# A change to a kernel

A Trainium2 kernel in Tile for eight cores. Each change is traced through the code before it is run; then its result is given, and at the end why.

## The inputs

From the reference program:

~~~python
D_MODEL = 2048
BATCH = 1
SEQ = 256
DEPTH = 2
GRID_W = 64
CTX_LEN = 256
HEAD_DIM = 128
BLOCK = 128
ROPE_THETA = 10000.0
EPS = 1e-6
NEG_INF = -1e30
A_HEADS = 8
A_KV_HEADS = 2
A_GROUP = A_HEADS // A_KV_HEADS
WINDOW = 128
A_WIDTH = A_HEADS * HEAD_DIM
A_KV = A_KV_HEADS * HEAD_DIM
B_WIDTH = 1024
HYENA_ORDER = 2
HYENA_BANDS = 16
HYENA_EMB = 1 + 2 * HYENA_BANDS
HYENA_HID = 64
SHORT_CONV = 3
DECAY_TARGET = 1e-2
DECAY_MAX = abs(math.log(DECAY_TARGET)) / 0.3
DECAY_MIN = abs(math.log(DECAY_TARGET)) / 1.5
C_HEADS = 8
C_KV_HEADS = 2
C_GROUP = C_HEADS // C_KV_HEADS
C_WIDTH = C_HEADS * HEAD_DIM
C_KV = C_KV_HEADS * HEAD_DIM
M_HEADS = 8
Q_LORA = 512
KV_LORA = 256
NOPE_DIM = 128
ROPE_DIM = 64
V_DIM = 128
QK_DIM = NOPE_DIM + ROPE_DIM
M_WIDTH = M_HEADS * V_DIM
BRANCH = A_WIDTH + B_WIDTH
EVEN_SPLIT = (A_WIDTH, A_KV, A_KV, 3 * B_WIDTH, BRANCH)
ODD_SPLIT = (C_WIDTH, C_KV, C_KV, Q_LORA, KV_LORA, ROPE_DIM, BRANCH)
EVEN_IN = sum(EVEN_SPLIT)
~~~

The reference program's inputs, by name, type and shape, before any split over the cores:

~~~text
x: bfloat16 [1, 256, 2048]
c: bfloat16 [1, 2048]
ctx: bfloat16 [1, 256, 2048]
c_ctx: bfloat16 [2048]
ada_w: bfloat16 [2, 2048, 6144]
ada_b: bfloat16 [2, 6144]
norm_g: bfloat16 [2, 2048]
w_out: bfloat16 [2, 2048, 2048]
ev_w_in: bfloat16 [1, 2048, 6656]
ev_qn_g: bfloat16 [1, 128]
ev_kn_g: bfloat16 [1, 128]
ev_sink: bfloat16 [1, 8]
ev_conv_w: bfloat16 [1, 3, 3072]
ev_conv_b: bfloat16 [1, 3072]
hy_w1: bfloat16 [1, 33, 64]
hy_b1: bfloat16 [1, 64]
hy_f1: bfloat16 [1, 64]
hy_w2: bfloat16 [1, 64, 64]
hy_b2: bfloat16 [1, 64]
hy_f2: bfloat16 [1, 64]
hy_w3: bfloat16 [1, 64, 4096]
hy_bias: bfloat16 [1, 2, 1024]
od_w_in: bfloat16 [1, 2048, 4416]
od_qn_g: bfloat16 [1, 128]
od_kn_g: bfloat16 [1, 128]
od_cq_g: bfloat16 [1, 512]
od_ckv_g: bfloat16 [1, 256]
od_wuq: bfloat16 [1, 512, 1536]
od_wukv: bfloat16 [1, 256, 2048]
od_mq_g: bfloat16 [1, 192]
od_mk_g: bfloat16 [1, 192]
~~~

## The kernel

This version passes the check below. Parts that the changes do not touch are left out, as marked.

~~~python
import math
import numpy as np
import ml_dtypes
import concourse.bass as bass
from concourse import mybir
BF = mybir.dt.bfloat16
F32 = mybir.dt.float32
FR = mybir.dt.float32r
ALU = mybir.AluOpType
ACT = mybir.ActivationFunctionType
AX = mybir.AxisListType
CB = ("core_a", "core_b", "hbm")
# ... lines 13 to 22 left out
def _tables():
    t = {}
    def rope(n_rot):
        pos = np.arange(L)
        row, col = (pos // 64).astype(np.float32), (pos % 64).astype(np.float32)
        nf = n_rot // 4
        inv = (10000.0 ** (-np.arange(nf, dtype=np.float32) / nf)).astype(np.float32)
        ang = np.concatenate([row[:, None] * inv, col[:, None] * inv], -1).astype(np.float32)
        c, s = np.cos(ang).T, np.sin(ang).T
        return np.stack([np.concatenate([c, c], 0), np.concatenate([s, s], 0)], 1).astype(np.float32)
# ... lines 33 to 38 left out
    def perm(n):
# ... lines 40 to 74 left out
def kernel(tc, ins, outs):
    nc = tc.nc
    V, S, P, T, DQ = nc.vector, nc.scalar, nc.gpsimd, nc.tensor, nc.sync
    pid = nc.partition_id()
    tabs = {k: nc.inline_tensor(v, name="tab_" + k) for k, v in _tables().items()}
    ds = bass.ds
    import contextlib
    es = contextlib.ExitStack()
    with es:
        cp = es.enter_context(tc.sbuf_pool(name="cp", bufs=1))
        wp = es.enter_context(tc.sbuf_pool(name="wp", bufs=1))
# ... lines 86 to 94 left out
        up = es.enter_context(tc.psum_pool(name="up", bufs=1))
        mp = es.enter_context(tc.psum_pool(name="mp", bufs=2))
        def acc(shape=(128, 512), dt=F32):
            return accp.tile(list(shape), dt, name="acc", tag="acc")
        def misc(shape=(128, 512), dt=F32):
            return mp.tile(list(shape), dt, name="misc", tag="misc")
        def mm(out, lhsT, rhs, start, stop):
            T.matmul(out, lhsT, rhs, start=start, stop=stop)
        def tmp(shape, dt, tag, bufs=None):
            return phase[1].tile(list(shape), dt, name=tag, tag=tag, bufs=bufs)
        I32 = mybir.dt.int32
        def rsqrt(dst, src, scale, n, p=128, its=2):
            x = tmp((128, n), F32, f"rsx{n}", 2)[0:p]
            V.tensor_scalar(x, src, scale, EPS, op0=ALU.mult, op1=ALU.add)
            i = tmp((128, n), I32, f"rsi{n}", 2)[0:p]
            V.tensor_scalar(i, x.bitcast(I32), 1, None, op0=ALU.logical_shift_right)
            V.tensor_scalar(dst.bitcast(I32), i, -1.0, float(0x5F3759DF), op0=ALU.mult, op1=ALU.add)
            V.tensor_scalar(x, x, -0.5, None, op0=ALU.mult)
            a = tmp((128, n), F32, f"rsa{n}", 2)[0:p]
            for _ in range(its):
                V.tensor_tensor(a, dst, x, op=ALU.mult)
                V.tensor_tensor(a, a, dst, op=ALU.mult)
                V.scalar_tensor_tensor(dst, a, 1.5, dst, op0=ALU.add, op1=ALU.mult)
        def gathers(items):
            with tc.collective(replica_groups=G8, shared_outs=[d for d, _ in items], sems=len(items)) as cc:
                for i, (d, s) in enumerate(items):
# ... lines 121 to 126 stand in the diff
            DQ.dma_start(out=dst[0:1, 0, 0:2], in_=src[0:1, 0, 0:2])
        hv = cp.tile([4, 64], BF, name="hv")
        for i, k in enumerate(("hy_b1", "hy_f1", "hy_b2", "hy_f2")):
            S.dma_start(out=hv[i:i + 1, :], in_=ins[k][:, :])
        hw2 = tmp((64, 64), BF, "hw2")
        S.dma_start(out=hw2[:], in_=ins["hy_w2"][0])
        zf = tmp((33, 256), F32, "zf")
        S.dma_start(out=zf[:], in_=tabs["zfeat"][:, :])
        hw1 = tmp((33, 64), BF, "hw1")
        S.dma_start(out=hw1[:], in_=ins["hy_w1"][0])
        xo = tmp((128, 4, 256), BF, "xo")
        for s, nm in enumerate(("x", "ctx")):
            DQ.dma_start(out=xo[:, 2 * s:2 * s + 2, :], in_=ins[nm][0].rearrange("(a p) n -> p a n", p=128)[:, :, ds(pid * 256, 256)])
        ident = cp.tile([128, 128], F32, name="ident")
        DQ.dma_start(out=ident[:], in_=tabs["ident"][:, :])
        adaw = {}
        def load_ada(l, part, hold=False):
            w = wp.tile([128, 16, 256], BF, name=f"ada{l}{part}", tag="ada", bufs=2)
            if hold:
# ... lines 146 to 155 stand in the diff
        va = cp.tile([8, 256], BF, name="va")
# ... lines 157 to 164 stand in the diff
            rows[name] = (r, n)
            DQ.dma_start(out=vb[r:r + n, 0:w], in_=src)
        wev = ins["ev_w_in"][0].rearrange("(k p) n -> p k n", p=128)
        W0 = {}
        def w4(name, shape=(128, 16, 128)):
            return wp.tile(list(shape), BF, name=name, tag="w4", bufs=6)
        def load_w0(name, off, hold=None):
            w = w4("w0" + name)
            if hold is not None:
                after(w, hold)
            DQ.dma_start(out=w[:], in_=wev[:, :, ds(off, 128)])
            W0[name] = w
        HYO = 1536
        vrow("cw", ins["ev_conv_w"].rearrange("o t (s n) -> (o t s) n", s=3)[:, ds(pid * 128, 128)], 9)
        vrow("cb", ins["ev_conv_b"].rearrange("o (s n) -> (o s) n", s=3)[:, ds(pid * 128, 128)], 3)
        vrow("hb", ins["hy_bias"][0][:, ds(pid * 128, 128)], 2)
        vrow("eq", ins["ev_qn_g"][:, :], 1)
        vrow("ek", ins["ev_kn_g"][:, :], 1)
        load_ada(0, 0, hold=True)
        load_w0("z", pid * 128 + HYO + 2048)
        hw3 = tmp((64, 4, 128), BF, "hw3")
# ... lines 186 to 193 stand in the diff
        vrow("ckv", ins["od_ckv_g"][0].rearrange("(a b) -> a b", b=128), 2)
        vrow("mqn", ins["od_mq_g"][:, 0:128], 1)
        vrow("mkn", ins["od_mk_g"][:, 0:128], 1)
        vrow("mqr", ins["od_mq_g"][:, 128:192], 1, 64)
# ... lines 198 to 244 stand in the diff
            tot = cp.tile([128, 4], F32, name="tot" + name)
            V.tensor_reduce(tot[:], SG[:].rearrange("p r i -> p i r"), axis=AX.X, op=ALU.add)
            r = cp.tile([128, 4], F32, name="rst" + name)
            rsqrt(r[:], tot[:], 1.0 / 2048, 4)
            return r
        def rows_bc(r, n=4, out=None):
            pb = out if out is not None else misc((128, 512))
            for i in range(n):
                dh = tmp((128, 128), BF, "rdh", 4)
                S.activation(dh[:], identb[:], ACT.Copy, scale=r[:, i:i + 1])
                dl = tmp((128, 128), BF, "rdl", 4)
                V.scalar_tensor_tensor(dl[:], identb[:], r[:, i:i + 1], dh[:], op0=ALU.mult, op1=ALU.subtract)
# ... lines 257 to 262 stand in the diff
        S.activation(cs[:], pc[:], ACT.Silu)
# ... lines 264 to 285 stand in the diff
        V.tensor_copy(hvT[:], phv[:])
        hw1f = tmp((33, 64), F32, "hw1f")
# ... lines 288 to 293 stand in the diff
        C3 = TWO_PI - C1 - C2
        MAGIC = 12582912.0
        def sin_layer(ps, bi, fi):
            a = tmp((64, 256), F32, "sina")
            V.tensor_scalar(a[:], ps, hvT[:, bi:bi + 1], hvT[:, fi:fi + 1], op0=ALU.add, op1=ALU.mult)
            n = tmp((64, 256), F32, "sinn")
            V.tensor_scalar(n[:], a[:], 1.0 / TWO_PI, MAGIC, op0=ALU.mult, op1=ALU.add)
            V.tensor_scalar(n[:], n[:], MAGIC, None, op0=ALU.subtract)
            for cc_ in (C1, C2, C3):
                V.scalar_tensor_tensor(a[:], n[:], -cc_, a[:], op0=ALU.mult, op1=ALU.add)
            V.tensor_scalar(a[:], a[:], 3.1415925, -3.1415925, op0=ALU.min, op1=ALU.max)
# ... lines 305 to 354 stand in the diff
            ph = misc((128, 4, 128))
            for h in range(2):
                mm(ph[:], h2h[:, h, c * 128:(c + 1) * 128], hw3[:], h == 0, h == 1)
            hd = tmp((128, 2, 2, 128), F32, "hd", 2)
# ... lines 359 to 367 stand in the diff
        hn = tmp((128, 2, 2, 128), F32, "hn")
        S.copy(hn[:], pn[:])
# ... lines 370 to 391 stand in the diff
        V.tensor_copy(vbT[:], pvb[:])
# ... lines 393 to 417 stand in the diff
            o = tmp((128, 2, 256), F32, f"cv{si}")
            pv = ps[:].rearrange("p (s t) -> p s t", s=2)
            S.activation(o[:], pv, ACT.Identity, scale=taps[1], bias=vec("cb", si))
# ... lines 421 to 433 stand in the diff
                    mm(pu[:, ft], dft[:, c, ft * 128:(ft + 1) * 128], zT[:, c], c == 0, c == 1)
            Y = tmp((128, 4, 2, 128), FR, "Y")
            bc = lambda K: K[:, :, order:order + 1, :].to_broadcast([128, 2, 2, 128])
            m1 = tmp((128, 2, 2, 128), F32, "m1")
            m2 = tmp((128, 2, 2, 128), F32, "m2")
            V.tensor_tensor(m1[:], pu[:, 0:2], bc(KA), op=ALU.mult)
# ... lines 440 to 447 left out
        def lc_inv(Y, zt, order, xm, zname):
            py = misc((128, 2, 256))
            for s in range(2):
                for fc in range(4):
                    mm(py[:, s], Y[:, fc, s, :], idft[:, fc, :], fc == 0, fc == 3)
            zn = tmp((128, 2, 256), F32, zname)
            V.scalar_tensor_tensor(zn[:], zt[:], vec("hb", order), py[:], op0=ALU.mult, op1=ALU.add)
            V.tensor_tensor(zn[:], zn[:], xm, op=ALU.mult)
            return zn
        def tokss(ps, n, d, r_name, its=2):
            sq = tmp((128, 512), FR, "sq")
            S.activation(sq[0:d, 0:n], ps, ACT.Square)
            pss = misc((128, 4, 2))
            for i in range(n // 128):
                mm(pss[:, i, :], sq[0:d, i * 128:(i + 1) * 128], ones1[0:d, 0:2], True, True)
            r = tmp((128, 4), F32, r_name)
            rsqrt(r[:, 0:n // 128], pss[:, 0:n // 128, 0], 1.0 / d, n // 128, its=its)
            return r
        def gained(ps, g, n, d=128):
            o = tmp((128, 512), F32, "hq", 2)
            S.activation(o[0:d, 0:n], ps, ACT.Copy, scale=g)
            return o
        def headnorm(ps, g, n, d=128):
            r = tokss(ps, n, d, "hnr")
            o = gained(ps, g, n, d)
            pb = rows_bc(r, n // 128)
            V.tensor_tensor(o[0:d, 0:n], o[0:d, 0:n], pb[0:d, 0:n], op=ALU.mult)
            return o
        def rope(o, n, tab, pm, d=128):
            pr = misc((128, 512))
            mm(pr[0:d, 0:n], pm, o[0:d, 0:n], True, True)
            m = tmp((128, 256), F32, "ropem")
            V.tensor_tensor(m[0:d, 0:n], pr[0:d, 0:n], tab[:, 1, :], op=ALU.mult)
            m2 = tmp((128, 256), F32, "ropem2")
            V.tensor_tensor(m2[0:d, 0:n], o[0:d, 0:n], tab[:, 0, :], op=ALU.mult)
            V.tensor_tensor(o[0:d, 0:n], m2[0:d, 0:n], m[0:d, 0:n], op=ALU.add)
        def split(dst, src):
            S.copy(dst[0], src)
            V.tensor_tensor(dst[1], src, dst[0], op=ALU.subtract)
        def gate(ps, n=512, tag="gate"):
            th = tmp((128, n), F32, "gth")
            S.activation(th[:, 0:n], ps, ACT.Tanh, scale=0.5)
            g = tmp((128, n), F32, tag)
# ... lines 491 to 546 stand in the diff
            V.tensor_reduce(m[:], ps[:, 0:nk], axis=AX.X, op=ALU.max)
            nm = tmp((128, 1), F32, "sm_nm", 4)
            if snk is not None:
                V.tensor_scalar(nm[:], m[:], nr, snk[:, 1:2], op0=ALU.mult, op1=ALU.min)
            else:
                V.tensor_scalar(nm[:], m[:], nr, None, op0=ALU.mult)
# ... lines 553 to 563 left out
        def av(e, dg, nk, oT, q0, vch):
            pp = misc((128, 512))
            n = nk // 128
            for c in range(n):
                mm(pp[:, c * 128:(c + 1) * 128], e[:, c * 128:(c + 1) * 128], dg[:], True, True)
            pT = tmp((128, 512), BF, "sm_pT", 2)
            V.tensor_copy(pT[:, 0:nk], pp[:, 0:nk])
# ... lines 571 to 581 stand in the diff
                mm(ps[:, 0:256], identb[:], mask[:, qt, :], False, True)
            return nk, softmax(ps, nk, nrq0[:, qt:qt + 1], rq0[:, qt:qt + 1], nsk)
# ... lines 584 to 606 stand in the diff
        DQ.dma_start(out=wukv[:], in_=ins["od_wukv"][0].rearrange("(k p) n -> p k n", p=128))
        perm64 = cp.tile([64, 64], F32, name="perm64")
        DQ.dma_start(out=perm64[:], in_=tabs["perm64"][:, :])
        r128o = cp.tile([128, 2, 32], F32, name="r128o")
        DQ.dma_start(out=r128o[:], in_=tabs["rope128"][:, :, ds(pid * 32, 32)])
        r64o = cp.tile([64, 2, 32], F32, name="r64o")
        DQ.dma_start(out=r64o[:], in_=tabs["rope64"][:, :, ds(pid * 32, 32)])
        ada(1, 0)
        ada(1, 2)
        next_phase("p3")
# ... lines 617 to 630 stand in the diff
                S.activation(sq1[:, c, sl], hs[:, c, sl], ACT.Square)
        pss = misc((128, 4, 2))
        for i in range(4):
            for c in range(2):
                mm(pss[:, i, :], sq1[:, c, i * 128:(i + 1) * 128], ones1[:, 0:2], c == 0, c == 1)
        ss1 = cp.tile([128, 4], F32, name="ss1")
        V.tensor_copy(ss1[:], pss[:, :, 0])
        for c in range(2):
            for s in range(2):
                sl = slice(s * 256, s * 256 + 256)
# ... lines 641 to 645 left out
        for c in range(2):
            V.tensor_tensor(ha[:, c, :], ha[:, c, :], rb1[:], op=ALU.mult)
            for s in range(2):
                src = ha[:, c, s * 256:s * 256 + 256].rearrange("p (S t) -> p S t", S=8)
                b = adar[1, 0][:, c, s:s + 1]
                S.activation(ut[:, :, c, 0, s, :], src, ACT.Identity, bias=b)
                V.scalar_tensor_tensor(ut[:, :, c, 1, s, :], src, b, ut[:, :, c, 0, s, :], op0=ALU.add, op1=ALU.subtract)
        for c in range(2):
# ... lines 654 to 660 stand in the diff
                cc.remote_dma_broadcast_einops(UG[i][:], ul[i][:].rearrange("p c t -> p (c t)"), remote_sem=cc.sems[1 + i], repeat="R p f -> S p R f")
            cc.wait_inc(cc.sems[0], 16, acquire=[Utok[:]])
            for i in range(2):
                cc.wait_inc(cc.sems[1 + i], 16, acquire=[UG[i][:]])
        w1q = w4("w1q")
        after(w1q, Utok)
        DQ.dma_start(out=w1q[:], in_=wod[:, :, ds(pid * 128, 128)])
        w1g = [w4(f"w1g{h}") for h in range(2)]
        for h in range(2):
# ... lines 670 to 680 stand in the diff
            for c in range(2):
                T.transpose(phr[:, a, c * 128:(c + 1) * 128], hs[:, c, a * 128:(a + 1) * 128], ident[:])
        S.copy(h1r[:], phr[:])
        pg = misc((128, 256))
# ... lines 685 to 696 left out
        vs_v = KSb[:, 256:384].rearrange("p (a t) -> p a t", a=2)
        mkr_v = KSb[:, 384:512].rearrange("p (h t) -> p h t", h=2)
        UT = Utok[:].rearrange("p r (c h x) -> p r c h x", c=2, h=2)
# ... lines 700 to 706 stand in the diff
            o = tmp((128, 64), F32, "tpo", 9)
            h = n // 2
            lo = tmp((128, 64), F32, "tpl", 2)
            S.copy(lo[0:w, 0:h], ps[0:w, h:n])
            V.tensor_tensor(o[0:w, 0:h], ps[0:w, 0:h], lo[0:w, 0:h], op=ALU.add)
# ... lines 712 to 715 left out
        def multinorm(tiles, gs, n, d, scale):
            pss = misc((128, 64))
            for i, o in enumerate(tiles):
                sq = tmp((128, 64), FR, "msq", 4)
# ... lines 720 to 727 left out
        multinorm(mkv, [vec("ckv", i) for i in range(2)], 64, 128, 0.5)
        for a in range(2):
            split((mkv_v[:, a, 0, :], mkv_v[:, a, 1, :]), mkv[a][:])
        mkr = tproj(1280, 64, both, 128, True)
        kt = [tproj(128 * a, 128, both, 128, True) for a in range(2)]
# ... lines 733 to 739 stand in the diff
            S.copy(vs_v[:, a, :], pvt[:, 0:64])
        multinorm([mkr], [vec("mkr", 0, 64)], 64, 64, 2.0)
        rope(mkr, 32, r64o, perm64[:], 64)
        split((mkr_v[0:64, 0, :], mkr_v[0:64, 1, :]), mkr[0:64, :])
        for a in range(2):
# ... lines 745 to 751 stand in the diff
        for h in range(2):
            for k in range(16):
                mm(pq1[:, 0:256], w1q[:, k, :], ugr(k, h), h == 0 and k == 0, h == 1 and k == 15)
        rq1 = tokss(pq1[:, 0:256], 256, 128, "rq1")
        q1 = gained(pq1[:, 0:256], qsc[:, 1:2], 256)
        rope(q1, 256, r128, perm[:])
# ... lines 758 to 816 left out
        def score_c(qt):
            qs = slice(qt * 128, (qt + 1) * 128)
            ps = acc()
# ... lines 820 to 822 left out
        def score_m(qt):
            qs = slice(qt * 128, (qt + 1) * 128)
            ps = acc()
# ... lines 826 to 834 left out
        for qt in range(2):
# ... lines 836 to 839 left out
        for qt in range(2):
# ... lines 841 to 844 left out
        pf = [acc(), acc()]
        for h in range(2):
            for a in range(2):
                for R in range(8):
                    mm(pf[a][:, 0:256], OG[h][:, R, a * 128:(a + 1) * 128], wo1[h][:, R, :], h == 0 and R == 0, h == 1 and R == 7)
        for a in range(2):
# ... lines 851 to 857 stand in the diff
        next_phase(None)
~~~

## The check

Each version is built for the chip and then run in the instruction-level simulator with its race detector on. The run must end, and the outputs must be finite and agree with the reference within bounds. A version can fail by a data race, a semaphore race, a deadlock, NaN or inf, wrong values, a read of memory that it has not written, or a refusal by the build. The simulator fills memory that was never written with NaN and refuses most reads of bytes that still belong to an earlier tile. Tile gives a tile its slot at its first write; tiles of one tag take their slots in the order in which the code first writes them, while other ready work may be reordered; a deadlock over slots is found when the kernel is built.

## Change 1, to the kernel above

~~~diff
--- before.py
+++ after.py
@@ -121,6 +121,9 @@
                     cc.remote_dma_broadcast_einops(d, s, remote_sem=cc.sems[i], repeat="R p f -> S p R f")
                 for i, (d, s) in enumerate(items):
                     cc.wait_inc(cc.sems[i], 16, acquire=[d])
+        EN = mybir.EngineType
+        man = tc.manual_schedule(engines={EN.SP, EN.PE, EN.DVE, EN.Activation})
+        man.__enter__()
         kvh = pid // 4
         tb = pid % 4
         def after(dst, src):
@@ -146,10 +149,21 @@
                 V.tensor_copy(w[0:1, 0, 0:4], ss[0:1, :])
             DQ.dma_start(out=w[:], in_=ins["ada_w"][l].rearrange("(k p) n -> p k n", p=128)[:, :, ds(pid * 256 + part * 2048, 256)])
             adaw[l, part] = w
+        vb = cp.tile([32, 128], BF, name="vb")
+        V.memset(vb[:], 0.0)
+        ones_m = cp.tile([128, 128], F32, name="ones_m")
+        V.memset(ones_m[:], 1.0)
+        ones128 = cp.tile([128, 128], FR, name="ones128")
+        V.tensor_scalar(ones128[:], ones_m[:], 1.0 / 128, None, op0=ALU.mult)
+        ones1 = cp.tile([128, 128], FR, name="ones1")
+        V.tensor_copy(ones1[:], ones_m[:])
+        onesb = cp.tile([128, 128], BF, name="onesb")
+        V.memset(onesb[:], 1.0)
         ss = cp.tile([128, 4], F32, name="ss")
         for i in range(4):
             junk = tmp((128, 256), BF, "junk", 2)
             V.scalar_tensor_tensor(junk[:], xo[:, i, :], 1.0, xo[:, i, :], op0=ALU.mult, op1=ALU.mult, accum_out=ss[:, i:i + 1])
+        identb = cp.tile([128, 128], BF, name="identb")
         crow = cp.tile([32, 128], BF, name="crow")
         P.dma_start(out=crow[0:16, :], in_=ins["c"][0].rearrange("(k p) -> k p", p=128))
         P.dma_start(out=crow[16:32, :], in_=ins["c_ctx"][:].rearrange("(k p) -> k p", p=128))
@@ -157,8 +171,6 @@
         P.dma_start(out=va[0:6, :], in_=ins["ada_b"].rearrange("l (t n) -> (l t) n", t=3)[:, ds(pid * 256, 256)])
         P.dma_start(out=va[6:8, :], in_=ins["norm_g"][:, ds(pid * 256, 256)])
         load_ada(0, 1)
-        vb = cp.tile([32, 128], BF, name="vb")
-        V.memset(vb[:], 0.0)
         rows = {}
         def vrow(name, src, n, w=128):
             r = sum(x[1] for x in rows.values())
@@ -186,8 +198,7 @@
         DQ.dma_start(out=hw3[:], in_=ins["hy_w3"][0].rearrange("h (o n) -> h o n", o=4)[:, :, ds(pid * 128, 128)])
         dec = tmp((128, 2, 128), F32, "dec")
         DQ.dma_start(out=dec[:], in_=tabs["decay"][:, :, ds(pid * 128, 128)])
-        dft = wp.tile([128, 2, 512], FR, name="dft", tag="dft")
-        DQ.dma_start(out=dft[:].bitcast(F32), in_=tabs["dft"][:, :, :])
+        load_w0("x1", pid * 128 + HYO)
         vrow("oq", ins["od_qn_g"][:, :], 1)
         vrow("ok", ins["od_kn_g"][:, :], 1)
         vrow("cq", ins["od_cq_g"][0].rearrange("(a b) -> a b", b=128), 4)
@@ -198,47 +209,40 @@
         vrow("mkr", ins["od_mk_g"][:, 128:192], 1, 64)
         U0 = {(c, hl): wp.tile([128, 8, 512], BF, name=f"U0{c}{hl}", tag="u0" + "abcd"[2 * c + hl]) for c in range(2) for hl in range(2)}
         wod = ins["od_w_in"][0].rearrange("(k p) n -> p k n", p=128)
-        w1a = [wp.tile([128, 8, 1024], BF, name=f"w1a{i}") for i in range(2)]
+        w1a = [wp.tile([128, 4, 1024], BF, name=f"w1a{i}") for i in range(2)]
         def load_w1a(i):
-            DQ.dma_start(out=w1a[i][:], in_=wod[:, 8 * i:8 * i + 8, 1024:2048])
+            if i > 1:
+                w1a.append(wp.tile([128, 4, 1024], BF, name=f"w1a{i}", tag=f"ob{i - 2}"))
+            DQ.dma_start(out=w1a[i][:], in_=wod[:, 4 * i:4 * i + 4, 1024:2048])
         def w0tail():
-            load_w0("x1", pid * 128 + HYO, U0[0, 0])
-            load_w0("x2", pid * 128 + HYO + 1024)
-            R["idft"] = wp.tile([128, 4, 256], FR, name="idft", tag="idft")
-            DQ.dma_start(out=R["idft"][:].bitcast(F32), in_=tabs["idft"][:, :, :])
+            load_w0("x2", pid * 128 + HYO + 1024, U0[0, 0])
+            DQ.dma_start(out=dft[:].bitcast(F32), in_=tabs["dft"][:, :, :])
+            DQ.dma_start(out=idft[:].bitcast(F32), in_=tabs["idft"][:, :, :])
+            load_w0("gb", pid * 128 + 5632)
             load_w0("q", pid * 128)
             load_w0("k", kvh * 128 + 1024)
             load_w0("v", kvh * 128 + 1280)
-            R["r128x"] = cp.tile([128, 2, 128], F32, name="r128x")
-            DQ.dma_start(out=R["r128x"][:], in_=tabs["rope128x"][:, :, ds(tb * 128, 128)])
-            R["perm"] = cp.tile([128, 128], F32, name="perm")
-            DQ.dma_start(out=R["perm"][:], in_=tabs["perm128"][:, :])
-            R["r128"] = cp.tile([128, 2, 256], F32, name="r128")
-            DQ.dma_start(out=R["r128"][:], in_=tabs["rope128"][:, :, :])
-            R["sink"] = cp.tile([128, 1], BF, name="sink")
-            DQ.dma_start(out=R["sink"][:], in_=ins["ev_sink"][:, :].to_broadcast([128, 1]))
-            R["mask"] = cp.tile([128, 2, 256], BF, name="mask")
-            DQ.dma_start(out=R["mask"][:], in_=tabs["mask"][:, :, :])
+            DQ.dma_start(out=r128x[:], in_=tabs["rope128x"][:, :, ds(tb * 128, 128)])
+            DQ.dma_start(out=perm[:], in_=tabs["perm128"][:, :])
+            DQ.dma_start(out=r128[:], in_=tabs["rope128"][:, :, :])
+            DQ.dma_start(out=sink[:], in_=ins["ev_sink"][:, :].to_broadcast([128, 1]))
+            DQ.dma_start(out=mask[:], in_=tabs["mask"][:, :, :])
             load_w0("ga", pid * 128 + 4608)
-            load_w0("gb", pid * 128 + 5632)
             load_ada(0, 2)
             load_ada(1, 1)
-            R["wo0"] = [w4(f"wo0{i}", (128, 8, 256)) for i in range(2)]
             for i in (1, 0):
-                DQ.dma_start(out=R["wo0"][i][:], in_=ins["w_out"][0].rearrange("(k p) n -> p k n", p=128)[:, 8 * i:8 * i + 8, :])
-            after(w1a[0], W0["gb"])
+                R["wo0"].insert(0, w4(f"wo0{i}", (128, 8, 256)))
+                DQ.dma_start(out=R["wo0"][0][:], in_=ins["w_out"][0].rearrange("(k p) n -> p k n", p=128)[:, 8 * i:8 * i + 8, :])
             load_w1a(0)
-        R = {}
-        identb = cp.tile([128, 128], BF, name="identb")
-        V.tensor_copy(identb[:], ident[:])
-        ones_m = cp.tile([128, 128], F32, name="ones_m")
-        V.memset(ones_m[:], 1.0)
-        ones128 = cp.tile([128, 128], FR, name="ones128")
-        V.tensor_scalar(ones128[:], ones_m[:], 1.0 / 128, None, op0=ALU.mult)
-        ones1 = cp.tile([128, 128], FR, name="ones1")
-        V.tensor_copy(ones1[:], ones_m[:])
-        onesb = cp.tile([128, 128], BF, name="onesb")
-        V.memset(onesb[:], 1.0)
+            load_w1a(1)
+        R = {"wo0": []}
+        dft = wp.tile([128, 2, 512], FR, name="dft", tag="dft")
+        idft = wp.tile([128, 4, 256], FR, name="idft", tag="idft")
+        r128x = cp.tile([128, 2, 128], F32, name="r128x")
+        perm = cp.tile([128, 128], F32, name="perm")
+        r128 = cp.tile([128, 2, 256], F32, name="r128")
+        sink = cp.tile([128, 1], BF, name="sink")
+        mask = cp.tile([128, 2, 256], BF, name="mask")
         def stat_gather(ssl, name):
             SG = cp.tile([128, 8, 4], F32, name="SG" + name)
             gathers([(SG[:], ssl)])
@@ -257,6 +261,7 @@
                 mm(pb[:, i * 128:(i + 1) * 128], onesb[:], dh[:], True, False)
                 mm(pb[:, i * 128:(i + 1) * 128], onesb[:], dl[:], False, True)
             return pb
+        V.tensor_copy(identb[:], ident[:])
         pc = misc((128, 32), BF)
         T.transpose(pc[:], crow[:], identb[0:32, 0:32])
         cs = tmp((128, 32), F32, "cs")
@@ -264,22 +269,17 @@
         scb = cp.tile([128, 2, 2, 16], BF, name="scb")
         V.tensor_copy(scb[:, 0].rearrange("p s k -> p (s k)"), cs[:])
         V.tensor_tensor(scb[:, 1].rearrange("p s k -> p (s k)"), cs[:], scb[:, 0].rearrange("p s k -> p (s k)"), op=ALU.subtract)
+        xown = cp.tile([128, 2, 512], BF, name="xown")
+        pxo = misc((128, 2, 512), BF)
+        for c in range(2):
+            for i in range(4):
+                T.transpose(pxo[:, c, i * 128:(i + 1) * 128], xo[:, i, c * 128:(c + 1) * 128], identb[:])
+        V.tensor_copy(xown[:], pxo[:])
         pva = misc((128, 2, 8), BF)
         for c in range(2):
             T.transpose(pva[:, c, :], va[:, c * 128:(c + 1) * 128], identb[0:8, 0:8])
         vaT = cp.tile([128, 2, 8], F32, name="vaT")
         V.tensor_copy(vaT[:], pva[:])
-        xown = cp.tile([128, 2, 512], BF, name="xown")
-        pxo = misc((128, 2, 512), BF)
-        for c in range(2):
-            for i in range(4):
-                T.transpose(pxo[:, c, i * 128:(i + 1) * 128], xo[:, i, c * 128:(c + 1) * 128], identb[:])
-        V.tensor_copy(xown[:], pxo[:])
-        rst = stat_gather(ss[:], "0")
-        prb = rows_bc(rst)
-        xn = tmp((128, 2, 512), F32, "xn")
-        for c in range(2):
-            V.tensor_tensor(xn[:, c, :], xown[:, c, :], prb[:], op=ALU.mult)
         phv = misc((64, 4), BF)
         T.transpose(phv[:], hv[:], identb[0:4, 0:4])
         hvT = cp.tile([64, 4], F32, name="hvT")
@@ -288,6 +288,46 @@
         V.tensor_copy(hw1f[:], hw1[:])
         hw2f = tmp((64, 64), F32, "hw2f")
         V.tensor_copy(hw2f[:], hw2[:])
+        adar = {}
+        def ada(l, part):
+            pa = misc((128, 2, 2, 2))
+            for c in range(2):
+                for k in range(16):
+                    mm(pa[:, c], adaw[l, part][:, k, c * 128:(c + 1) * 128], scb[:, :, :, k], k == 0, k == 15)
+            s = tmp((128, 2, 2), F32, "adas", 2)
+            r = cp.tile([128, 2, 2], F32, name=f"adar{l}{part}")
+            S.copy(s[:], pa[:, :, 1, :])
+            for c in range(2):
+                V.scalar_tensor_tensor(r[:, c, :], pa[:, c, 0, :], vaT[:, c, 3 * l + part:3 * l + part + 1], s[:, c, :], op0=ALU.add, op1=ALU.add)
+            if part == 1:
+                for c in range(2):
+                    V.tensor_scalar(r[:, c, :], r[:, c, :], 1.0, vaT[:, c, 6 + l:7 + l], op0=ALU.add, op1=ALU.mult)
+            adar[l, part] = r
+        rst = stat_gather(ss[:], "0")
+        prb = rows_bc(rst, out=acc())
+        ada(0, 1)
+        xn = tmp((128, 2, 512), F32, "xn")
+        for c in range(2):
+            V.tensor_tensor(xn[:, c, :], xown[:, c, :], prb[:], op=ALU.mult)
+        xa = tmp((128, 2, 512), F32, "xa")
+        for c in range(2):
+            for s in range(2):
+                sl = slice(s * 256, s * 256 + 256)
+                V.tensor_scalar(xa[:, c, sl], xn[:, c, sl], adar[0, 1][:, c, s:s + 1], None, op0=ALU.mult)
+        ada(0, 0)
+        us = {}
+        for c in range(2):
+            for hl in range(2):
+                us[c, hl] = tmp((128, 512), BF, f"us{c}{hl}")
+            for s in range(2):
+                sl = slice(s * 256, s * 256 + 256)
+                S.activation(us[c, 0][:, sl], xa[:, c, sl], ACT.Identity, bias=adar[0, 0][:, c, s:s + 1])
+            for s in range(2):
+                sl = slice(s * 256, s * 256 + 256)
+                V.scalar_tensor_tensor(us[c, 1][:, sl], xa[:, c, sl], adar[0, 0][:, c, s:s + 1], us[c, 0][:, sl], op0=ALU.add, op1=ALU.subtract)
+        gathers([(U0[c, hl][:], us[c, hl][:]) for c in range(2) for hl in range(2)])
+        w0tail()
+        wo0 = R["wo0"]
         TWO_PI = 2 * math.pi
         C1 = 6.28125
         C2 = float(np.float32(TWO_PI - C1))
@@ -305,50 +345,25 @@
             h = tmp((64, 256), F32, "sinh", 2)
             S.activation(h[:], a[:], ACT.Sin)
             return h
+        PIECES = [(c, hl) for c in range(2) for hl in range(2)]
+        def piece(ps, nm, pi, last=3, first=0):
+            c, hl = PIECES[pi]
+            for R in range(8):
+                mm(ps[:], W0[nm][:, 2 * R + c, :], U0[c, hl][:, R, :], pi == first and R == 0, pi == last and R == 7)
         p1 = misc((64, 256))
         mm(p1[:], hw1f[:], zf[:], True, True)
         h1 = sin_layer(p1[:], 0, 1)
+        pz, px1, px2, pgb = acc(), acc(), acc(), acc()
+        piece(pz, "z", 0)
         p2 = misc((64, 256))
         mm(p2[:], hw2f[:], h1[:], True, True)
+        piece(px1, "x1", 0)
         h2 = sin_layer(p2[:], 2, 3)
         h2h = tmp((64, 2, 256), BF, "h2h")
         V.tensor_copy(h2h[:, 0, :], h2[:])
         V.tensor_tensor(h2h[:, 1, :], h2[:], h2h[:, 0, :], op=ALU.subtract)
-        adar = {}
-        def ada(l, part):
-            pa = misc((128, 2, 2, 2))
-            for c in range(2):
-                for k in range(16):
-                    mm(pa[:, c], adaw[l, part][:, k, c * 128:(c + 1) * 128], scb[:, :, :, k], k == 0, k == 15)
-            s = tmp((128, 2, 2), F32, "adas", 2)
-            r = cp.tile([128, 2, 2], F32, name=f"adar{l}{part}")
-            S.copy(s[:], pa[:, :, 1, :])
-            for c in range(2):
-                V.scalar_tensor_tensor(r[:, c, :], pa[:, c, 0, :], vaT[:, c, 3 * l + part:3 * l + part + 1], s[:, c, :], op0=ALU.add, op1=ALU.add)
-            if part == 1:
-                for c in range(2):
-                    V.tensor_scalar(r[:, c, :], r[:, c, :], 1.0, vaT[:, c, 6 + l:7 + l], op0=ALU.add, op1=ALU.mult)
-            adar[l, part] = r
-        ada(0, 1)
-        xa = tmp((128, 2, 512), F32, "xa")
-        for c in range(2):
-            for s in range(2):
-                sl = slice(s * 256, s * 256 + 256)
-                V.tensor_scalar(xa[:, c, sl], xn[:, c, sl], adar[0, 1][:, c, s:s + 1], None, op0=ALU.mult)
-        ada(0, 0)
-        us = {}
-        for c in range(2):
-            for hl in range(2):
-                us[c, hl] = tmp((128, 512), BF, f"us{c}{hl}")
-            for s in range(2):
-                sl = slice(s * 256, s * 256 + 256)
-                S.activation(us[c, 0][:, sl], xa[:, c, sl], ACT.Identity, bias=adar[0, 0][:, c, s:s + 1])
-            for s in range(2):
-                sl = slice(s * 256, s * 256 + 256)
-                V.scalar_tensor_tensor(us[c, 1][:, sl], xa[:, c, sl], adar[0, 0][:, c, s:s + 1], us[c, 0][:, sl], op0=ALU.add, op1=ALU.subtract)
-        gathers([(U0[c, hl][:], us[c, hl][:]) for c in range(2) for hl in range(2)])
-        w0tail()
-        idft, r128x, perm, r128, sink, mask, wo0 = (R[k] for k in ("idft", "r128x", "perm", "r128", "sink", "mask", "wo0"))
+        piece(pz, "z", 1)
+        piece(px1, "x1", 1)
         sd = tmp((128, 2, 2, 2, 128), FR, "sd")
         hab = tmp((128, 2, 2, 2, 128), FR, "hab")
         for c in range(2):
@@ -359,9 +374,11 @@
             V.tensor_tensor(hd[:].rearrange("p o d c -> p (o d) c"), ph[:], dec[:, c:c + 1, :].to_broadcast([128, 4, 128]), op=ALU.mult)
             if c == 0:
                 V.memset(hd[0:1, :, 1, :], 0.0)
+            S.activation(hab[:, c], hd[:], ACT.Abs)
             V.tensor_tensor(sd[:, c, 0], hd[:, :, 0, :], hd[:, :, 1, :], op=ALU.add)
             V.tensor_tensor(sd[:, c, 1], hd[:, :, 0, :], hd[:, :, 1, :], op=ALU.subtract)
-            S.activation(hab[:, c], hd[:], ACT.Abs)
+        piece(pz, "z", 2)
+        piece(px1, "x1", 2)
         pn = misc((128, 2, 2, 128))
         for c in range(2):
             mm(pn[:], ones1[:], hab[:, c], c == 0, c == 1)
@@ -370,22 +387,8 @@
         hin = tmp((128, 2, 128), F32, "hin")
         V.tensor_tensor(hin[:], hn[:, :, 0, :], hn[:, :, 1, :], op=ALU.add)
         V.reciprocal(hin[:], hin[:])
-        pk = up.tile([128, 4, 2, 128], F32, name="pk", tag="u")
-        for ft in range(4):
-            for c in range(2):
-                mm(pk[:, ft], dft[:, c, ft * 128:(ft + 1) * 128], sd[:, c, 0 if ft < 2 else 1], c == 0, c == 1)
-        pny = misc((128, 2, 128))
-        for c in range(2):
-            mm(pny[:], dft[:, c, 256:384], sd[:, c, 0], c == 0, c == 1)
-        KA = cp.tile([128, 2, 2, 128], F32, name="KA")
-        KB = cp.tile([128, 2, 2, 128], F32, name="KB")
-        KD = cp.tile([128, 2, 2, 128], F32, name="KD")
-        for ft in range(2):
-            V.tensor_tensor(KA[:, ft], pk[:, ft], hin[:], op=ALU.mult)
-            V.tensor_tensor(KB[:, ft], pk[:, 2 + ft], hin[:], op=ALU.mult)
-        V.memset(KB[0:1, 0], 0.0)
-        S.copy(KD[:], KA[:])
-        V.tensor_tensor(KD[0:1, 0], pny[0:1], hin[0:1], op=ALU.mult)
+        piece(pz, "z", 3)
+        piece(px1, "x1", 3)
         pvb = misc((128, 32), BF)
         T.transpose(pvb[:], vb[:], identb[0:32, 0:32])
         vbT = cp.tile([128, 32], F32, name="vbT")
@@ -393,25 +396,6 @@
         def vec(name, i=0, n=128):
             c = rows[name][0] + i
             return vbT[0:n, c:c + 1]
-        qsc = cp.tile([128, 4], F32, name="qsc")
-        V.tensor_scalar(qsc[:, 0:1], vec("eq"), 128 ** -0.5, None, op0=ALU.mult)
-        V.tensor_scalar(qsc[:, 1:2], vec("oq"), 128 ** -0.5, None, op0=ALU.mult)
-        V.tensor_scalar(qsc[:, 2:3], vec("mqn"), 192 ** -0.5, None, op0=ALU.mult)
-        V.tensor_scalar(qsc[:, 3:4], vec("mqr"), 192 ** -0.5, None, op0=ALU.mult)
-        PIECES = [(c, hl) for c in range(2) for hl in range(2)]
-        def proj_piece(ps, nm, c, hl, first, last):
-            for R in range(8):
-                mm(ps[:], W0[nm][:, 2 * R + c, :], U0[c, hl][:, R, :], first and R == 0, last and R == 7)
-        def proj(nm, hl2=True):
-            ps = acc()
-            pcs = PIECES if hl2 else [(0, 0), (1, 0)]
-            for i, (c, hl) in enumerate(pcs):
-                proj_piece(ps, nm, c, hl, i == 0, i == len(pcs) - 1)
-            return ps
-        pz, px1 = acc(), acc()
-        for ps, nm in ((pz, "z"), (px1, "x1")):
-            for i, (c, hl) in enumerate(PIECES):
-                proj_piece(ps, nm, c, hl, i == 0, i == 3)
         next_phase("p2")
         def conv3(ps, si):
             taps = [vec("cw", 3 * j + si) for j in range(3)]
@@ -421,13 +405,15 @@
             V.scalar_tensor_tensor(o[:, :, 1:256], pv[:, :, 0:255], taps[0], o[:, :, 1:256], op0=ALU.mult, op1=ALU.add)
             V.scalar_tensor_tensor(o[:, :, 0:255], pv[:, :, 1:256], taps[2], o[:, :, 0:255], op0=ALU.mult, op1=ALU.add)
             return o
-        def lc_fwd(zt, order):
+        def lc_tr(zt):
             pzt = misc((128, 2, 2, 128))
             for c in range(2):
                 for s in range(2):
                     T.transpose(pzt[:, c, s, :], zt[:, s, c * 128:(c + 1) * 128], ident[:])
             zT = tmp((128, 2, 256), FR, "zT")
             S.copy(zT[:], pzt[:].rearrange("p c s n -> p c (s n)"))
+            return zT
+        def lc_dft(zT, order):
             pu = up.tile([128, 4, 2, 128], F32, name="pu", tag="u")
             for ft in range(4):
                 for c in range(2):
@@ -491,56 +477,103 @@
             V.scalar_tensor_tensor(g[:, 0:n], th[:, 0:n], 1.0, ps, op0=ALU.add, op1=ALU.mult)
             return g
         z = conv3(pz, 2)
+        piece(px2, "x2", 0)
+        pk = up.tile([128, 4, 2, 128], F32, name="pk", tag="u")
+        for ft in range(4):
+            for c in range(2):
+                mm(pk[:, ft], dft[:, c, ft * 128:(ft + 1) * 128], sd[:, c, 0 if ft < 2 else 1], c == 0, c == 1)
+        pny = misc((128, 2, 128))
+        for c in range(2):
+            mm(pny[:], dft[:, c, 256:384], sd[:, c, 0], c == 0, c == 1)
+        KA = cp.tile([128, 2, 2, 128], F32, name="KA")
+        KB = cp.tile([128, 2, 2, 128], F32, name="KB")
+        KD = cp.tile([128, 2, 2, 128], F32, name="KD")
+        for ft in range(2):
+            V.tensor_tensor(KA[:, ft], pk[:, ft], hin[:], op=ALU.mult)
+            V.tensor_tensor(KB[:, ft], pk[:, 2 + ft], hin[:], op=ALU.mult)
+        V.memset(KB[0:1, 0], 0.0)
+        S.copy(KD[:], KA[:])
+        V.tensor_tensor(KD[0:1, 0], pny[0:1], hin[0:1], op=ALU.mult)
         x1 = conv3(px1, 0)
-        px2 = proj("x2")
-        Y = lc_fwd(z, 0)
-        pq = proj("q")
+        piece(px2, "x2", 1)
+        zT = lc_tr(z)
+        piece(px2, "x2", 2)
+        Y = lc_dft(zT, 0)
+        piece(px2, "x2", 3)
+        piece(pgb, "gb", 0)
         x2 = conv3(px2, 1)
         z2 = lc_inv(Y, z, 0, x1[:], "z2")
+        piece(pgb, "gb", 1)
+        zT = lc_tr(z2)
+        piece(pgb, "gb", 2)
+        Y = lc_dft(zT, 1)
+        piece(pgb, "gb", 3)
+        gb = gate(pgb[:], tag="gateb")
+        xg = tmp((128, 2, 256), F32, "xg")
+        V.scalar_tensor_tensor(xg[:].rearrange("p s t -> p (s t)"), x2[:].rearrange("p s t -> p (s t)"), 0.5, gb[:], op0=ALU.mult, op1=ALU.mult)
+        pq = acc()
+        piece(pq, "q", 0)
+        piece(pq, "q", 1)
+        ob = lc_inv(Y, z2, 1, xg[:], "cv0")
+        obhl = [tmp((128, 512), BF, f"obhl{i}") for i in range(2)]
+        split((obhl[0][:], obhl[1][:]), ob[:].rearrange("p s t -> p (s t)"))
+        piece(pq, "q", 2)
+        piece(pq, "q", 3)
+        qsc = cp.tile([128, 4], F32, name="qsc")
+        V.tensor_scalar(qsc[:, 0:1], vec("eq"), 128 ** -0.5, None, op0=ALU.mult)
+        V.tensor_scalar(qsc[:, 1:2], vec("oq"), 128 ** -0.5, None, op0=ALU.mult)
+        V.tensor_scalar(qsc[:, 2:3], vec("mqn"), 192 ** -0.5, None, op0=ALU.mult)
+        V.tensor_scalar(qsc[:, 3:4], vec("mqr"), 192 ** -0.5, None, op0=ALU.mult)
+        nsk = cp.tile([128, 2], F32, name="nsk")
+        V.tensor_copy(nsk[:, 0:1], sink[:])
+        V.tensor_scalar(nsk[:, 1:2], nsk[:, 0:1], -1.0, None, op0=ALU.mult)
         pkk = acc((128, 128))
         pvo = acc((128, 128))
         for i, (c, hl) in enumerate(PIECES):
             for R in range(8):
                 mm(pkk[:], W0["k"][:, 2 * R + c, :], U0[c, hl][:, R, ds(tb * 128, 128)], i == 0 and R == 0, i == 3 and R == 7)
+        sqq = tmp((128, 512), FR, "sq")
+        S.activation(sqq[:], pq[:], ACT.Square)
+        qn = gained(pq[:], qsc[:, 0:1], 512)
+        sqk = tmp((128, 128), FR, "sqk")
+        S.activation(sqk[:], pkk[:], ACT.Square)
+        kn = gained(pkk[:], vec("ek"), 128)
         for c in range(2):
             for R in range(8):
                 mm(pvo[:], U0[c, 0][:, R, ds(tb * 128, 128)], W0["v"][:, 2 * R + c, :], c == 0 and R == 0, c == 1 and R == 7)
-        rq0 = tokss(pq[:], 512, 128, "rq0")
-        qn = gained(pq[:], qsc[:, 0:1], 512)
-        kn = headnorm(pkk[:], vec("ek"), 128)
+        pssq = misc((128, 5, 2))
+        for i in range(4):
+            mm(pssq[:, i, :], sqq[:, i * 128:(i + 1) * 128], ones1[:, 0:2], True, True)
+        mm(pssq[:, 4, :], sqk[:], ones1[:, 0:2], True, True)
+        r5 = tmp((128, 5), F32, "r5")
+        rsqrt(r5[:], pssq[:, :, 0], 1.0 / 128, 5)
+        rq0 = r5
+        pga = acc()
+        piece(pga, "ga", 0, 2)
+        prk = rows_bc(r5[:, 4:5], 1)
+        V.tensor_tensor(kn[:, 0:128], kn[:, 0:128], prk[:, 0:128], op=ALU.mult)
+        piece(pga, "ga", 2, 2)
+        kvs = tmp((128, 384), BF, "kvs")
+        S.copy(kvs[:, 256:384], pvo[:])
         rope(kn, 128, r128x, perm[:])
-        kvs = tmp((128, 384), BF, "kvs")
         split((kvs[:, 0:128], kvs[:, 128:256]), kn[:, 0:128])
-        S.copy(kvs[:, 256:384], pvo[:])
+        OB = [wp.tile([128, 8, 512], BF, name=f"OB{i}", tag=f"ob{i}") for i in range(2)]
+        gathers([(OB[i][:], obhl[i][:]) for i in range(2)])
         KVG0 = wp.tile([128, 8, 384], BF, name="KVG0", tag="oa")
         gathers([(KVG0[:], kvs[:])])
-        pga = proj("ga", False)
+        rope(qn, 256, r128, perm[:])
+        qhl = tmp((128, 2, 512), BF, "qhl")
+        split((qhl[:, 0, :], qhl[:, 1, :]), qn[:])
+        ga = gate(pga[:], tag="gatea")
         ada(0, 2)
         ada(1, 1)
         load_ada(1, 0)
         load_ada(1, 2)
-        Y = lc_fwd(z2, 1)
-        rope(qn, 256, r128, perm[:])
-        qhl = tmp((128, 2, 512), BF, "qhl")
-        split((qhl[:, 0, :], qhl[:, 1, :]), qn[:])
-        ga = gate(pga[:], tag="gatea")
-        pgb = proj("gb")
-        gb = gate(pgb[:], tag="gateb")
-        xg = tmp((128, 2, 256), F32, "xg")
-        V.scalar_tensor_tensor(xg[:].rearrange("p s t -> p (s t)"), x2[:].rearrange("p s t -> p (s t)"), 0.5, gb[:], op0=ALU.mult, op1=ALU.mult)
-        ob = lc_inv(Y, z2, 1, xg[:], "cv0")
-        obhl = [tmp((128, 512), BF, f"obhl{i}") for i in range(2)]
-        split((obhl[0][:], obhl[1][:]), ob[:].rearrange("p s t -> p (s t)"))
-        OB = [wp.tile([128, 8, 512], BF, name=f"OB{i}", tag="u0" + "ab"[i]) for i in range(2)]
-        gathers([(OB[i][:], obhl[i][:]) for i in range(2)])
         khl = tmp((128, 2, 512), BF, "khl")
         v0 = tmp((128, 4, 128), BF, "v0")
         for h in range(2):
             V.tensor_copy(khl[:, h, :].rearrange("p (r t) -> p r t", r=4), KVG0[:, ds(kvh * 4, 4), h * 128:(h + 1) * 128])
         V.tensor_copy(v0[:], KVG0[:, ds(kvh * 4, 4), 256:384])
-        nsk = cp.tile([128, 2], F32, name="nsk")
-        V.tensor_copy(nsk[:, 0:1], sink[:])
-        V.tensor_scalar(nsk[:, 1:2], nsk[:, 0:1], -1.0, None, op0=ALU.mult)
         PASS = ((0, 0), (0, 1), (1, 0))
         def softmax(ps, nk, nr, r, snk=None):
             m = tmp((128, 1), F32, "sm_m", 4)
@@ -571,11 +604,12 @@
             for c in range(n):
                 mm(oT[:, q0:q0 + 128], vch(c), pT[:, c * 128:(c + 1) * 128], c == 0, c == n - 1)
         nrq0 = tmp((128, 4), F32, "nrq0")
-        V.tensor_scalar(nrq0[:], rq0[:], -1.0, None, op0=ALU.mult)
+        V.tensor_scalar(nrq0[:], rq0[:, 0:4], -1.0, None, op0=ALU.mult)
+        pup = up.tile([128, 2, 512], F32, name="pup", tag="u")
         def score0(qt):
             lat = qt < 2
             nk, k0 = (512, 0) if lat else (256, 256)
-            ps = acc()
+            ps = pup[:, qt % 2, :]
             for n_, (a, b) in enumerate(PASS):
                 mm(ps[:, 0:nk], qhl[:, a, qt * 128:(qt + 1) * 128], khl[:, b, k0:512], n_ == 0, n_ == 2 and not lat)
             if lat:
@@ -584,23 +618,31 @@
         def av0(st, qt):
             nk, (e, dg) = st
             av(e, dg, nk, po, qt * 128, (lambda c: v0[:, c, :]) if qt < 2 else (lambda c: v0[:, 2 + c, :]))
+        pys = [acc(), acc()]
+        def wout0(c, ob_, w, first, last):
+            for R in range(8):
+                mm(pys[c][:], w[:, R, c * 128:(c + 1) * 128], ob_[:, R, :], first and R == 0, last and R == 7)
+        po = acc()
         st = [score0(0), score0(1)]
-        po = acc()
+        wout0(0, OB[0], wo0[1], True, False)
         av0(st[0], 0)
         st.append(score0(2))
         av0(st[1], 1)
         st.append(score0(3))
+        wout0(1, OB[0], wo0[1], True, False)
         av0(st[2], 2)
         av0(st[3], 3)
         oa = tmp((128, 512), BF, "oa")
         V.tensor_tensor(oa[:], po[:], ga[:], op=ALU.mult)
         OA = wp.tile([128, 8, 512], BF, name="OA", tag="oa")
         gathers([(OA[:], oa[:])])
+        wout0(0, OB[1], wo0[1], False, False)
+        wout0(1, OB[1], wo0[1], False, False)
         w1r = wp.tile([128, 16, 320], BF, name="w1r", tag="w1r")
         after(w1r, OB[1])
         DQ.dma_start(out=w1r[:], in_=wod[:, :, 2048:2368])
-        after(w1a[1], OB[1])
-        load_w1a(1)
+        load_w1a(2)
+        load_w1a(3)
         wuq = wp.tile([128, 4, 192], BF, name="wuq")
         DQ.dma_start(out=wuq[:], in_=ins["od_wuq"][0].rearrange("(k p) n -> p k n", p=128))
         wukv = wp.tile([128, 2, 256], BF, name="wukv")
@@ -617,14 +659,8 @@
         hs = wp.tile([128, 2, 512], F32, name="hs", tag="ada", bufs=2)
         sq1 = wp.tile([128, 2, 512], FR, name="sq1", tag="idft")
         ha = wp.tile([128, 2, 512], F32, name="ha", tag="ada", bufs=2)
-        pys = [acc(), acc()]
-        for h in range(2):
-            for c in range(2):
-                for R in range(8):
-                    mm(pys[c][:], wo0[1][:, R, c * 128:(c + 1) * 128], OB[h][:, R, :], h == 0 and R == 0, False)
-        for c in range(2):
-            for R in range(8):
-                mm(pys[c][:], wo0[0][:, R, c * 128:(c + 1) * 128], OA[:, R, :], False, R == 7)
+        for c in range(2):
+            wout0(c, OA, wo0[0], False, True)
             for s in range(2):
                 sl = slice(s * 256, s * 256 + 256)
                 V.scalar_tensor_tensor(hs[:, c, sl], pys[c][:, sl], adar[0, 2][:, c, s:s + 1], xown[:, c, sl], op0=ALU.mult, op1=ALU.add)
@@ -654,7 +690,7 @@
             S.copy(ul[0][:, c, :].rearrange("p (S t) -> p S t", S=8), ut[:, :, c, 0, 0, :])
             V.tensor_copy(ul[1][:, c, :].rearrange("p (S t) -> p S t", S=8), ut[:, :, c, 1, 0, :])
         Utok = wp.tile([128, 8, 256], BF, name="Utok", tag="dft")
-        UG = [wp.tile([128, 8, 512], BF, name=f"UG{i}", tag="u0" + "cd"[i]) for i in range(2)]
+        UG = [wp.tile([128, 8, 512], BF, name=f"UG{i}", tag="u0" + "ca"[i]) for i in range(2)]
         with tc.collective(replica_groups=G8, shared_outs=[Utok[:], UG[0][:], UG[1][:]], sems=3) as cc:
             cc.remote_dma_broadcast_einops(Utok[:], ut[:].rearrange("p S c h s t -> p S (c h s t)"), remote_sem=cc.sems[0], rearrange="R p S f -> S p R f")
             for i in range(2):
@@ -670,11 +706,13 @@
             after(w1g[h], Utok)
             DQ.dma_start(out=w1g[h][:], in_=wod[:, :, ds(pid * 128 + 2368 + 1024 * h, 128)])
         r64 = cp.tile([64, 2, 256], F32, name="r64")
+        DQ.dma_start(out=r64[0:1, 0, 0:1].bitcast(BF), in_=W0["v"][0:1, 0, 0:2])
         DQ.dma_start(out=r64[:], in_=tabs["rope64"][:, :, :])
         wo1 = [w4(f"wo1{i}", (128, 8, 256)) for i in range(2)]
         for i in range(2):
             after(wo1[i], Utok)
             DQ.dma_start(out=wo1[i][:], in_=ins["w_out"][1].rearrange("(k p) n -> p k n", p=128)[:, 8 * i:8 * i + 8, :])
+        man.__exit__(None, None, None)
         h1r = tmp((128, 2, 256), F32, "h1r")
         phr = misc((128, 2, 256))
         for a in range(2):
@@ -700,7 +738,7 @@
         def tproj(off, w, rhs_of, n, fold):
             ps = acc((128, 128))
             for k in range(16):
-                wt = w1a[k // 8][:, k % 8, off:off + w] if off < 1024 else w1r[:, k, off - 1024:off - 1024 + w]
+                wt = w1a[k // 4][:, k % 4, off:off + w] if off < 1024 else w1r[:, k, off - 1024:off - 1024 + w]
                 mm(ps[0:w, 0:n], wt, rhs_of(k // 2, k % 2), k == 0, k == 15)
             if not fold:
                 return ps
@@ -733,7 +771,7 @@
         multinorm(mq, [vec("cq", i) for i in range(4)], 32, 128, 0.25)
         for a in range(4):
             split((mq_v[:, a, 0, :], mq_v[:, a, 1, :]), mq[a][:, 0:32])
-        KVa = wp.tile([128, 8, 512], BF, name="KVa", tag="u0a")
+        KVa = wp.tile([128, 8, 512], BF, name="KVa", tag="u0b")
         gathers([(KVa[:], KSa[:])])
         for a in range(2):
             pvt = tproj(256 + 128 * a, 128, hi_only, 64, False)
@@ -745,7 +783,7 @@
             multinorm([kt[a]], [vec("ok")], 64, 128, 1.0)
             rope(kt[a], 32, r128o, perm[:])
             split((ks_v[:, a, 0, :], ks_v[:, a, 1, :]), kt[a][:])
-        KVb = wp.tile([128, 8, 512], BF, name="KVb", tag="u0b")
+        KVb = wp.tile([128, 8, 512], BF, name="KVb", tag="u0d")
         gathers([(KVb[:], KSb[:])])
         ugr = lambda k, h: UG[h][:, k // 2, (k % 2) * 256:(k % 2) * 256 + 256]
         pq1 = acc()
@@ -851,7 +889,7 @@
             ft = tmp((128, 256), F32, "ft", 2)
             V.tensor_tensor(ft[:], pf[a][:, 0:256], grow[:], op=ALU.mult)
             V.tensor_tensor(fo[a][:], ft[:], h1r[:, a, :], op=ALU.add)
-        FO = [wp.tile([128, 8, 256], BF, name=f"FO{a}", tag="u0" + "cd"[a]) for a in range(2)]
+        FO = [wp.tile([128, 8, 256], BF, name=f"FO{a}", tag="u0" + "ca"[a]) for a in range(2)]
         gathers([(FO[a][:], fo[a][:]) for a in range(2)])
         for a in range(2):
             DQ.dma_start(out=outs[0][0, a * 128:(a + 1) * 128, :].rearrange("p (r n) -> p r n", r=8), in_=FO[a][:])
~~~

### Trace

1. Hunks in order.
- 121: `tc.manual_schedule(engines={SP, PE, DVE, Activation})` entered; four queues now follow code order.
- 146/157: `vb`, `ones*` and `identb` allocated earlier; same names.
- 186/198: `x1` loaded early; `dft`, `idft`, `r128x`, `perm`, `r128`, `sink`, `mask` allocated once, loaded in `w0tail`; `w1a` becomes four [128,4,1024] tiles, two under tags `ob0`/`ob1`.
- 257 to 288: the `identb` copy moves down to just before `pc`; `xown`, `ada` and the U0 gathers move up; `prb` goes to an `acc` tile.
- 305 to 393: `piece` interleaves z and x1 with the filter; `pk`, `KA`, `KB`, `KD`, `qsc` leave this place.
- 421 to 491: `lc_fwd` split; `pk` through `KD` now follow `next_phase("p2")`; `r5` holds five statistics; `OB` moves to `ob0`/`ob1`.
- 571 to 617: scores in `pup` (tag `u`); `wout0` spreads the output projection.
- 654 to 851: `UG`, `KVa`, `KVb`, `FO` change `u0` letters; a new read of `W0["v"]` precedes the `r64` load; the manual schedule ends.

2. Early constants. `V.tensor_copy(identb[:], ident[:])` stands before `T.transpose(pc[:], crow[:], identb[0:32, 0:32])`; `rows_bc`, which also reads `identb`, is only called later. `vb` is memset before any `vrow` DMA. `ss` is written by the four `accum_out` operations before `load_ada(0, 0, hold=True)` copies from it. These close.

3. `wo0` order. For i = 1, the list becomes [wo01], and index 0 receives rows 8:16. For i = 0, `insert(0, ...)` gives [wo00, wo01], and index 0 receives rows 0:8. `wo0[1]` meets OB and `wo0[0]` meets OA, as before. The loop `for R in range(8)` at kernel level rebinds `R` only after `wo0 = R["wo0"]`. Closed.

4. `w1a`. Index `k // 4` runs 0,0,0,0,1,...,3 for k = 0..15, and `k % 4` stays inside four rows. Bytes: two 8 KiB tiles plus two 8 KiB `ob` tags are 32 KiB per partition, equal to the former two 16 KiB tiles. `load_w1a(2)` and `(3)` follow the four `wout0` calls reading OB in code order. Space and order close.

5. PSUM. `pz, px1, px2, pgb` are four `acc` tiles; the count of `accp` buffers is left out. Later `pq, pkk, pvo, pga` are four too, then `pys[0], pys[1], po` are three. The previous users are read earlier in code. `pup` is [128,2,512] F32, 4 KiB, two banks, the same size as `pu`; qt = 0,1,2,3 use halves 0,1,0,1. Score 2 comes after the softmax of score 0. `pssq` groups each have start and stop in one matmul, so cleared bits cost nothing under the Trainium skill's page "PSUM — Partial Sum Buffer".

6. Numbers. `pz` runs 32 matmuls: start only at piece 0, R = 0, and stop at piece 3, R = 7. `pga` uses pieces 0 and 2 with `last=2`, so it starts and stops once. `pys[c]` takes 8 from OB[0] with start, 8 from OB[1], 8 from OA with stop. `r5[:, 0:4]` carries the q statistics and column 4 the k statistic, all with 1/128. `nrq0` reads `rq0[:, 0:4]`. Values agree.

7. Tmp lifetimes over the phase boundary. `sd` and `hin` come from `tmp`, which is `phase[1].tile(...)`, before `next_phase("p2")`. Their readers now stand after it, among them `mm(pk[:, ft], dft[...], sd[...])`, `V.tensor_tensor(KA[:, ft], pk[:, ft], hin[:], ...)` and the `KD` line. Before the change every such reader stood before the boundary. Does the new phase take the old phase's bytes? The body of `next_phase` is in the part left out, so that cannot be settled.
If it does, `z = conv3(pz, 2)` is the first writer of the new phase. Its ACT write would wait for the old tile to be released. On DVE, the two `scalar_tensor_tensor` lines of `conv3` wait for that ACT write, and the `KA` line that reads `hin` stands behind them in the manual order. With `hin` or the whole region at stake, that is a cycle: ACT waits for DVE's `KA`, DVE's `KA` waits behind `conv3`. `sd` alone would not close it, since PE reaches `pk` without `z`. The danger stays open.

8. The `w4` ring, six buffers. First writes in order: z 0, x1 1, x2 2, gb 3, q 4, k 5, v 6, ga 7, wo01 8, wo00 9, w1q 10, w1g0 11, w1g1 12, wo10 13, wo11 14. In rotation v takes slot 0 after z, and w1g1, index 12, takes slot 0 after v.
For the early part: v waits for z's piece 3, ga for x1's, wo01 for x2's, wo00 for gb's. The SP queue is blocked at v while `dft` and `idft` are already ahead of it, so `pk` can still run. `r128x`, `perm` and `sink` sit behind v but are used after pz is done. No cycle here.

9. The new read. `DQ.dma_start(out=r64[0:1, 0, 0:1].bitcast(BF), in_=W0["v"][0:1, 0, 0:2])` is an accessor of v, and v is released only after all its accessors. The code order on SP is `after(w1g[0], Utok)`, its load, `after(w1g[1], Utok)`, its load, then this read. Shape and type agree (one F32 is two BF), and `r64` is overwritten by its real load afterwards, so the values are harmless.
Is the slot harmless? If slots rotate in order, w1g1 must wait for v, v's release needs the `r64` read, and that read is behind w1g1's write on the same SP queue, held there by the manual schedule. That is a cycle which no other engine can break: PE's final use of v, the `pvo` matmul, is already past. If any free slot may be taken, then q, k, ga, wo01 and wo00 have freed five slots by then and w1g1 gets one. Which of the two the allocator does is not in the printed lines.

10. `u0` letters. U0 uses a,b,c,d; its last readers are the k, v and `ga` matmuls, before the UG collective. UG takes c and a, KVa b, KVb d, each free by then. FO takes c and a after the last printed UG reads. Remote writes go through `shared_outs`. Nothing here repeats a live letter.

11. Collectives. OB's gather stands before KVG0's; `obhl` is complete before `kvs`, and no operand of the first depends on the second. KVG0 and OA share `oa`, and the `khl`/`v0` copies of KVG0 stand before OA in code. No cycle is seen.

12. Weighing. Arithmetic, index and PSUM checks close. Two places remain, and both lead to the same kind of failure now that the four queues may not be reordered: the read of `W0["v"]` behind the sixth later `w4` tile, and the reads of `hin`/`sd` behind the first writers of the next phase. The first is the more exact: 12 − 6 = 6 buffers, with the releasing read directly behind the waiting write on one queue. Each depends on a builder detail or a left-out line, so a pass is possible if slots come from any free place and the phases do not overlap. The forecast is a deadlock over slots, found when the kernel is built.

Verdict before the run: it deadlocks (chance of passing: 32 in 100).

### Result

The version deadlocked.

~~~text
concourse.bass_interp.DeadlockException: Deadlock detected!
Tile wo01_413 (needed by I-414, InstDMACopy from kernel.py::235) is waiting for a slot of tag 'w4' of pool 'wp' (bufs=6); all of that tag's slots are held by w0ga_407, w0gb_394, w0k_398, w0q_396, w0v_400, w0x2_389.
If the tiles on a line above must be live at the same time, raise bufs= for their tag or give some of them another tag.
Core 0, ins I-416, InstDMACopy from kernel.py::235 deadlocked waiting for instruction I-414, InstDMACopy from kernel.py::235 to start in instruction I-416
Core 0, ins I-417, InstDMACopy from kernel.py::216 deadlocked waiting for instruction I-416, InstDMACopy from kernel.py::235 to start in instruction I-417
Core 0, ins I-418, InstDMACopy from kernel.py::216 deadlocked waiting for instruction I-417, InstDMACopy from kernel.py::216 to start in instruction I-418
Core 0, ins I-547, BassTilePoolBoundary (release boundary of pool p1) from kernel.py::89 deadlocked waiting for instruction I-584, InstTensorTensor from kernel.py::496 to complete in instruction I-547
Core 0, ins I-547, BassTilePoolBoundary (release boundary of pool p1) from kernel.py::89 deadlocked waiting for instruction I-578, InstTensorTensor from kernel.py::492 to complete in instruction I-547
Core 0, ins I-547, BassTilePoolBoundary (release boundary of pool p1) from kernel.py::89 deadlocked waiting for instruction I-579, InstTensorTensor from kernel.py::493 to complete in instruction I-547
Core 0, ins I-547, BassTilePoolBoundary (release boundary of pool p1) from kernel.py::89 deadlocked waiting for instruction I-580, InstTensorTensor from kernel.py::492 to complete in instruction I-547
Core 0, ins I-547, BassTilePoolBoundary (release boundary of pool p1) from kernel.py::89 deadlocked waiting for instruction I-581, InstTensorTensor from kernel.py::493 to complete in instruction I-547
[cut]
~~~

## Trying a fix

Step 7 found this cycle. The boundary of p1, I-547, waits for I-578 to I-581 (the `KA`/`KB` lines) and I-584 (`KD`), which stand behind `z = conv3(pz, 2)` on DVE. `wo01` only waits behind it for `x2`. Both the boundary and `z` must follow `KD`.

~~~diff
--- before.py
+++ after.py
@@ -397,5 +397,4 @@
             c = rows[name][0] + i
             return vbT[0:n, c:c + 1]
-        next_phase("p2")
         def conv3(ps, si):
             taps = [vec("cw", 3 * j + si) for j in range(3)]
@@ -477,5 +476,4 @@
             V.scalar_tensor_tensor(g[:, 0:n], th[:, 0:n], 1.0, ps, op0=ALU.add, op1=ALU.mult)
             return g
-        z = conv3(pz, 2)
         piece(px2, "x2", 0)
         pk = up.tile([128, 4, 2, 128], F32, name="pk", tag="u")
@@ -495,4 +493,6 @@
         S.copy(KD[:], KA[:])
         V.tensor_tensor(KD[0:1, 0], pny[0:1], hin[0:1], op=ALU.mult)
+        next_phase("p2")
+        z = conv3(pz, 2)
         x1 = conv3(px1, 0)
         piece(px2, "x2", 1)
~~~

Every printed reader of `sd` and `hin` now precedes the p2 boundary, and only function definitions crossed it, so no further tile is added to either phase. `pk` needs no `z`. Then `x2` can finish and give `wo01` a slot. The remaining risk is the `W0["v"]` read behind `w1g1`: with v, `w1q` and `w1g0` held, three of six slots are still free, unless slots rotate strictly. Other faults may have been hidden. Chance of passing: 77 in 100.

The patched version passed the check.

The run confirms that the order of `KD`, boundary and `z` cures the deadlock for the check; the patched version was not run on a chip. No run tested the moved boundary or the moved `z` alone. So "must follow" is too strong: `z` moved alone would likely break the cycle too. Not only function definitions crossed the boundary: `piece(px2, "x2", 0)` and the block from `pk` to the `KD` line did too, but they take no tile from `tmp`, so neither phase gains one. The patch gives up issuing `conv3(pz, 2)` ahead of the filter block. No other printed place needs mending.

## Why change 1 failed

A pool's release boundary waits for every reader of the old phase's tiles, wherever the code places it. Under `man`, such a reader on SP, PE, DVE or Activation may not stand on its engine behind work that needs a tile of the new phase. Before the change the block that reads `sd` and `hin` stood before `next_phase("p2")`, so each of its reads preceded both the boundary and `z`.

On a chip. The build stops while the instructions are being ordered, so no program exists and nothing reaches a chip.

The trace in hindsight. Step 7 decided it. It left the matter open because the body of `next_phase` is left out; the result settles it.

Step 7 is right in "`sd` alone would not close it, since PE reaches `pk` without `z`": the late readers of `sd` are the `pk` and `pny` matmuls on PE, and it is `hin` that the DVE lines read.

Step 12 ranked the wrong place first: "The first is the more exact". The printed part of the message names no `W0["v"]` read, and the patched version keeps that line and the ring arithmetic and passes, so step 9's cycle does not occur. Step 9 had left the rotation of slots open; step 12 left it open too, but ranked this place first all the same.

To carry over. When instructions are moved past a pool's phase change under a manual schedule, check each operand's pool: a read of an old-phase tile makes the release boundary wait on itself when it has to wait for work that needs a new-phase tile, whether it stands behind that work on its own engine or waits for it through another engine. The `KD` line on DVE does both: it also waits for `S.copy(KD[:], KA[:])`, which stands behind the ACT write of `z`.
